# A change to a kernel

A Trainium2 kernel in raw Bass. Each change is traced through the code before it is run; then its result is given, and at the end why.

## The inputs

From the reference program:

~~~python
D_MODEL = 1024
BATCH = 1
SEQ = 1024
DEPTH = 1
HEAD_DIM = 64
N_Q_HEADS = D_MODEL // HEAD_DIM
N_KV_HEADS = 2
GQA_GROUP = N_Q_HEADS // N_KV_HEADS
WINDOW = 128
ATTN_WIDTH = N_Q_HEADS * HEAD_DIM
KV_WIDTH = N_KV_HEADS * HEAD_DIM
N_BUCKETS = 32
MAX_DISTANCE = 128
SGU_WIDTH = D_MODEL
SGU_GROUPS = 8
SGU_GROUP_DIM = SGU_WIDTH // SGU_GROUPS
CHUNK = 128
N_BRANCHES = 2
EPS = 1e-6
NEG_INF = -1e30
SPLITS = (ATTN_WIDTH, KV_WIDTH, KV_WIDTH, ATTN_WIDTH, SGU_WIDTH, SGU_WIDTH, SGU_WIDTH, D_MODEL, D_MODEL)
IN_COLS = 2 * ATTN_WIDTH + 2 * KV_WIDTH + 3 * SGU_WIDTH + N_BRANCHES * D_MODEL
kernel_name = "hybrid_swa_sink_gmlp_gated_block"
_drawn_inputs = setup_inputs
def setup_inputs(seed: int = 0) -> dict:
    key = jax.random.key(seed)
    ks = jax.random.split(key, 16)
    f32 = jnp.float32
    nrm = lambda k, shape, s: jax.random.normal(k, shape, f32) * s
    return {
        "x": nrm(ks[0], (BATCH, SEQ, D_MODEL), 1.0),
        "rel_bias": nrm(ks[1], (N_BUCKETS, N_Q_HEADS), 0.5),
        "pre_norm": 1.0 + nrm(ks[2], (DEPTH, D_MODEL), 0.05),
        "post_norm": 1.0 + nrm(ks[3], (DEPTH, D_MODEL), 0.05),
        "w_in": nrm(ks[4], (DEPTH, D_MODEL, IN_COLS), D_MODEL ** -0.5),
        "sinks": nrm(ks[5], (DEPTH, N_Q_HEADS), 0.5),
        "sgu_ln_g": 1.0 + nrm(ks[6], (DEPTH, SGU_WIDTH), 0.05),
        "sgu_ln_b": nrm(ks[7], (DEPTH, SGU_WIDTH), 0.02),
        "w_spatial": nrm(ks[8], (DEPTH, SGU_GROUPS, CHUNK, CHUNK), CHUNK ** -0.5),
        "b_spatial": 1.0 + nrm(ks[9], (DEPTH, SGU_GROUPS, CHUNK), 0.1),
        "w_branch_a": nrm(ks[10], (DEPTH, ATTN_WIDTH, D_MODEL), ATTN_WIDTH ** -0.5),
        "w_branch_b": nrm(ks[11], (DEPTH, SGU_WIDTH, D_MODEL), SGU_WIDTH ** -0.5),
        "w_out": nrm(ks[12], (DEPTH, D_MODEL, D_MODEL), D_MODEL ** -0.5),
    }
def setup_inputs(seed=0):
    import zlib
    import numpy as np
    out = dict(_drawn_inputs(seed))
    spreads = {}
    factors = {'sinks': 8.0, 'sgu_ln_g': 2.929, 'sgu_ln_b': 7.314}
    for name, (base, spread) in spreads.items():
        noise = np.random.default_rng([zlib.crc32(name.encode()), seed]).standard_normal(out[name].shape)
        drawn = base * np.exp(spread * noise) if base else spread * noise
        out[name] = __import__('jax').numpy.asarray(drawn.astype(out[name].dtype))
    for name, factor in factors.items():
        out[name] = (out[name] * factor).astype(out[name].dtype)
    return out
~~~

## The kernel

This version passes the check below. Parts that the changes do not touch are left out, as marked.

~~~python
import numpy as np
import concourse.bass as bass
from concourse import mybir
from contextlib import ExitStack
P = 128
D_MODEL = 1024
SEQ = 1024
HEAD_DIM = 64
N_HEADS = D_MODEL // HEAD_DIM
N_KV = 2
KT = D_MODEL // P
NT = SEQ // P
HALF = 512
# ... lines 14 to 22 left out
OPW = 4 * HALF
# ... lines 24 to 33 left out
FIRST_U, PAIRS = 16, 24
U_ORDER = (0, 4, 1, 5, 2, 6, 3, 7)
LEFT = {1: 0, 2: 1, 6: 2, 7: 3, 5: 4, 3: 5, 4: 6}
RIGHT = {1: 0, 2: 1, 6: 2, 7: 3, 5: 4, 4: 5, 3: 6}
STEPS = (2, 6, 7, 5, 1, 3, 4)
ORDER = (1, 2, 7, 4, 6, 5, 3)
BRANCH_A, BRANCH_B, OUTPUT = 0, 1, 2
def phase(st, x):
    return 7 * st + ORDER.index(x)
# ... lines 43 to 73 left out
class Chain:
    def __init__(self, eng, sem):
        self.eng, self.sem, self.k = eng, sem, 0
    def link(self, ins):
        self.k += 1
        ins.then_inc(self.sem, 1)
        self.eng.wait_ge(self.sem, self.k)
def build(nc, x, rel_bias, pre_norm, post_norm, w_in, sinks, sgu_ln_g, sgu_ln_b,
# ... lines 82 to 103 left out
    with ExitStack() as ctx:
        def sb(name, shape, dt=f32, scope=ctx):
            return scope.enter_context(nc.sbuf_tensor(name, shape, dt))
        def sem(name):
            return ctx.enter_context(nc.semaphore(name))
        ident = sb("ident", [P, P])
        before = sb("before", [P, P])
# ... lines 111 to 161 left out
        with ExitStack() as s3:
            right1 = sb("right1", [P, 2 * OPW], f32r, s3)
            w_a = sb("w_a", [P, 2 * OPW], f32, s3)
            left = [sb(f"left{b}", [P, 2 * OPW], f32r, s3) for b in range(2)]
# ... lines 166 to 168 left out
            p1 = sb("p1", [P, OPW], f32, s3)
            p7 = sb("p7", [P, OPW], f32, s3)
            p74 = sb("p74", [P, OPW], f32, s3)
            t3 = sb("t3", [P, OPW], f32, s3)
            s3_buf = sb("s3_buf", [P, OPW], f32, s3)
            tb = [sb(f"tb{b}", [P, OPW], f32, s3) for b in range(2)]
# ... lines 175 to 178 left out
        ps_t = ctx.enter_context(nc.psum_tensor("ps_t", [P, 1024], f32))
        ps_m = ctx.enter_context(nc.psum_tensor("ps_m", [P, 1024], f32))
# ... lines 181 to 183 left out
        bank_a = (ps_t[:, 0:HALF], ps_t[:, HALF:1024], ps_m[:, 0:HALF], ps_m[:, HALF:1024])
        bank_d = (*ps_a, ps_b, ps_c)
        right = (right0, right1)
# ... lines 187 to 224 left out
        mm_ok, gu_ok, um_ok, tg_ok, uprod_ok = sem("mm_ok"), sem("gu_ok"), sem("um_ok"), sem("tg_ok"), sem("uprod_ok")
        gb_out = [sem(f"gb_out{b}") for b in range(2)]
        sq = sem("sq")
        a_in = {q: sem(f"a_in{q}") for q in (11, 12, 21, 22)}
        g_in = {q: sem(f"g_in{q}") for q in (11, 12, 21, 22)}
        ta_in = {q: sem(f"ta_in{q}") for q in (11, 12, 21, 22)}
# ... lines 231 to 238 stand in the diff
        dve_own, pool_own = sem("dve_own"), sem("pool_own")
        block = ctx.enter_context(nc.Block())
        def slot(i):
            return mv[:, bass.ds(i * 2 * OPW, 2 * OPW)]
# ... lines 243 to 246 left out
        def vb_hi_tile(k):
            return mv[:, bass.ds(2 * 2 * OPW + k * 1024, 1024)]
        def vb_lo_tile(k):
            return mv[:, bass.ds(2 * 2 * OPW + 8192 + k * 1024, 1024)]
# ... lines 251 to 273 left out
        acc_q = {11: acc_a[:, 0:OPW], 22: acc_a[:, OPW:2 * OPW], 12: acc_b[:, 0:OPW], 21: acc_b[:, OPW:2 * OPW]}
        w_q = {11: w_a[:, 0:OPW], 12: w_a[:, OPW:2 * OPW], 21: w_b[:, 0:OPW], 22: w_b[:, OPW:2 * OPW]}
        g_q = {11: g_a[:, 0:OPW], 21: g_a[:, OPW:2 * OPW], 22: g_b[:, 0:OPW], 12: g_b[:, OPW:2 * OPW]}
        tb_q = {11: tb[0][:, :], 21: tb[1][:, :], 22: tb[0][:, :], 12: tb[1][:, :]}
# ... lines 278 to 289 stand in the diff
        vb_by_dve = tuple(k for k in range(KT) if k not in vb_by_pool)
        def wait_vb_lo(eng, k):
            if k in vb_by_pool:
                eng.wait_ge(vb_lo_pool, vb_by_pool.index(k) + 1)
            else:
                eng.wait_ge(vb_lo_dve, vb_by_dve.index(k) + 1)
        def k3(buf):
            return buf.rearrange("p (k s) -> p k s", k=KT)
        def h_dst(x, half, t):
            base = h_part(4 * half, t)[:, bass.ds(x * OPW, OPW)]
# ... lines 300 to 304 left out
        def wait_raw(eng, load):
            eng.wait_ge(raw_in[load % 3], raw_count(load))
# ... lines 307 to 311 left out
        def _(sp):
# ... lines 313 to 437 left out
            def gate_out(n, i, dst, src, half, signal):
                sp.wait_ge(mt_ok, 4 * (n // 2) + i + 1)
                sp.dma_start(dst[bass.ds(n // 2, 1), :, half * HALF:(half + 1) * HALF].rearrange("a p s -> p (a s)"), src).then_inc(signal, 16)
# ... lines 441 to 457 left out
            def u_out(i):
                sp.wait_ge(uprod_ok, 2 * i + 2)
                sp.dma_start(gb_d[bass.ds(U_ORDER[i], 1), :, :].rearrange("a p s -> p (a s)"), m_buf[i % 2]).then_inc(gb_out[i % 2], 16)
            def quarter(src, q):
                k, c = {11: (0, 0), 12: (0, 1), 21: (1, 0), 22: (1, 1)}[q]
                return src[4 * k:4 * k + 4, :, c * HALF:(c + 1) * HALF].rearrange("k p s -> p k s")
# ... lines 464 to 489 stand in the diff
            def y_store(r, h):
                sp.dma_start(rows(r, slice(h * HALF, (h + 1) * HALF)), x_r[r][:, h * HALF:(h + 1) * HALF]).then_inc(y_out, 16)
# ... lines 492 to 504 left out
            for n in range(PAIRS):
                for s in range(7):
# ... lines 507 to 536 left out
                    if n == FIRST_U + 2 and s == 2:
                        for h in range(2):
                            sp.wait_ge(ga_out[h], 16 * HEAD_PAIRS)
                        load_right(BRANCH_A, 11)
                        load_right(BRANCH_A, 21)
                    if n == PAIRS - 1 and s == 1:
                        sp.wait_ge(prod, DONE[n, 2])
                        load_left(BRANCH_A, 11)
                        load_left(BRANCH_A, 12)
                    if n == PAIRS - 1 and s == 4:
                        sp.wait_ge(prod, DONE[n, 5])
# ... lines 548 to 577 stand in the diff
                load_rows(r)
            for i in range(4):
                for h in range(2):
# ... lines 581 to 588 left out
        def _(pe):
            def vb_mms(t, first, last):
                b = t % 2
                for m in range(first, last):
                    k, x, hf = m // 6, (m % 6) // 2, m % 2
                    left = h_part(k, t)[:, bass.ds((OPW if x == 2 else 0) + (k % 4) * HALF + (t % 4) * P, P)]
                    right = (vb_lo_tile if x == 1 else vb_hi_tile)(k)[:, hf * HALF:(hf + 1) * HALF]
                    ins = nc.tensor.matmul(acc[b][:, hf * HALF:(hf + 1) * HALF], left, right, start=(m < 2), stop=(m >= 46),
# ... lines 597 to 634 left out
            def kv_mms(b, cols, first, last):
                for m in range(first, last):
                    k, x, hf = m // 6, (m % 6) // 2, m % 2
                    w = slice(cols.start + k * P, cols.start + (k + 1) * P)
                    right = h_part(k, 4 * hf)[:, bass.ds((OPW if x == 1 else 0) + (k % 4) * HALF, HALF)]
# ... lines 640 to 682 left out
            def product_mms(n, x, first, last):
                bank = {1: ps_a[n % 2], 6: ps_a[n % 2], 5: ps_a[n % 2], 3: ps_a[n % 2], 2: ps_b, 7: ps_c, 4: ps_c}[x]
                right = slot(RIGHT[x])
                left = LEFT[x] * HALF
# ... lines 687 to 799 left out
            for n in range(1, PAIRS):
                for s in range(7):
# ... lines 802 to 804 left out
                    elif n + 1 < PAIRS:
                        product(n + 1, 1, attention_at(n, s))
            def square_unit(st, x, i):
                f = phase(st, x)
                if i == 0:
                    pe.wait_ge(ll_ok, f + 1)
                    pe.wait_ge(rl_ok, f + 1)
                if x == 1 and st:
                    pe.wait_ge(gated_ok, 16 * (st - 1) + 12 + i + 1)
                if x == 1 and not st and i == 0:
                    pe.wait_ge(oadd_ok, 4 * HEAD_PAIRS)
                    pe.wait_ge(scores_used, 8 * HEAD_PAIRS)
                    pe.wait_ge(ptl_ok, 8 * HEAD_PAIRS)
# ... lines 818 to 825 stand in the diff
                    pe.wait_ge(p1_ok, 4 * st + i + 1)
                if x == 5:
                    pe.wait_ge(c_ok, 12 * st + 4 + i + 1)
                if x == 3:
                    pe.wait_ge(c_ok, 12 * st + 8 + i + 1)
                bank = bank_d[i] if x in (2, 7, 4) else bank_a[i]
                l, r = left[f % 2], right[f % 2]
                for m in range(12):
                    k, y = m // 3, m % 3
                    c = (OPW if y == 2 else 0) + k * HALF + i * P
                    ins = nc.tensor.matmul(bank, l[:, c:c + P], r[:, (OPW if y == 1 else 0) + k * HALF:(OPW if y == 1 else 0) + (k + 1) * HALF],
                                           start=(m == 0 and x in (1, 2, 7)), stop=(m == 11), skip_group_check=True)
                ins.then_inc(sq, 1)
            for st in range(3):
                for x in ORDER:
# ... lines 841 to 843 left out
        def _(act):
            def vb_hi(k):
                act.wait_ge(vb_in[k % 4], 16 * (k // 4 + 1))
                nc.scalar.activation(vb_hi_tile(k), land[k % 4], ACT.Copy).then_inc(vb_hi_ok, 1)
# ... lines 848 to 904 left out
            def t_hi(j):
                act.wait_ge(t_ok, 4 * j + 4)
                act.wait_ge(unit_done, NT)
                dst = mv[:, :].rearrange("p (o x k s) -> p o x k s", o=7, x=2, k=4)[:, 2:6, 0, j, :]
# ... lines 909 to 975 left out
            def q_hi(n, half):
                p = n // 2
                cols = slice(half * HALF, (half + 1) * HALF)
                if half == 0:
                    act.wait_ge(c11_ok, n + 1)
                    src = ps_b
                else:
                    act.wait_ge(prod, DONE[n, 3])
                    src = ps_a[n % 2]
# ... lines 985 to 1028 left out
            def u_tanh(n, half):
                i = n - FIRST_U
                if half == 1:
                    act.wait_ge(c22_ok, n + 1)
                    if i:
                        act.wait_ge(uprod_ok, 2 * i - 1)
# ... lines 1035 to 1037 left out
                else:
                    act.wait_ge(c21_ok, n + 1)
                    if i:
                        act.wait_ge(uprod_ok, 2 * i)
                    nc.scalar.activation(tt[:, S1h], e2[n % 2], ACT.Tanh, scale=0.5).then_inc(tg_ok, 1)
            def left_hi_square(f):
                st, x = f // 7, ORDER[f % 7]
                if f < 2:
                    act.wait_ge(prod, DONE[PAIRS - 1, (6, 7)[f]])
                else:
                    act.wait_ge(sq, 4 * (f - 1))
# ... lines 1049 to 1055 stand in the diff
            def right_hi_square(f):
                st, x = f // 7, ORDER[f % 7]
                if f == 1:
                    act.wait_ge(prod, DONE[PAIRS - 1, 1])
                if f >= 2:
                    act.wait_ge(sq, 4 * (f - 1))
                if x in (7, 5, 6, 4):
# ... lines 1063 to 1069 stand in the diff
                dst, ok = {1: (p1, p1_ok), 7: (p7, p7_ok), 4: (p74, p74_ok)}[x]
                nc.scalar.activation(tile(dst, i), src, ACT.Copy).then_inc(ok, 1)
            def square_out(x, i):
                if x == 3:
# ... lines 1074 to 1080 stand in the diff
                    act.wait_ge(osq_ok, count - 3)
                nc.scalar.activation(out_junk[i], src, ACT.Square, accum_out=ssq_o[:, col:col + 1]).then_inc(osq_ok, 1)
            def scale_out(i):
                act.wait_ge(ors_ok, i + 1)
                act.wait_ge(ow_ok, 8 + i + 1)
                for buf in (p74, p7):
                    nc.scalar.activation(tile(buf, i), tile(buf, i), ACT.Copy, scale=rstd_o[:, 4 + i:5 + i]).then_inc(os_ok, 1)
            def v_hi(d):
                for kv, buf in ((0, v_st), (1, v_tmp)):
                    ins = nc.scalar.activation(
                        buf[:, :].rearrange("p (c t x d) -> p c t x d", c=2, t=NT, x=2)[:, d, :, 0, :],
                        gate[1 - d][:, :].rearrange("p (t v d) -> p t v d", t=NT, v=N_KV)[:, :, kv, :], ACT.Copy)
# ... lines 1093 to 1110 left out
            def attend(p, k):
# ... lines 1112 to 1115 left out
                if k >= 7 and k % 2:
# ... lines 1117 to 1123 left out
                    nc.scalar.activation(o_tmp[g % 2][64:128, :], o[0:64, 256:512], ACT.Copy).then_inc(otmp_ok, 1)
            def after(n, s):
# ... lines 1126 to 1131 left out
                if s == 1:
# ... lines 1133 to 1139 left out
                    if n == PAIRS - 1:
                        right_hi_square(1)
                if s == 2:
                    if n and kind(n - 1) == "Q":
                        gate_tanh(n - 1, 1)
# ... lines 1145 to 1150 stand in the diff
                    if kind(n) == "U":
                        u_tanh(n, 1)
                    if kind(n) == "Q":
                        gate_tanh(n, 0)
                    left_hi(n + 1, 6)
# ... lines 1156 to 1162 stand in the diff
                        merge_tanh(n, 2)
                    if kind(n) == "Q":
# ... lines 1165 to 1172 stand in the diff
            mix_copy(NT - 2)
            vn_split(NT - 1)
# ... lines 1175 to 1178 left out
            nc.scalar.activation(k_tmp[0][:, :], acc[0][:, :], ACT.Copy).then_inc(khi_ok, 1)
# ... lines 1180 to 1183 left out
            nc.scalar.activation(gate[0][:, :], acc[1][:, :], ACT.Copy, scale=0.25).then_inc(vf_ok, 1)
# ... lines 1185 to 1188 left out
            nc.scalar.activation(gate[1][:, :], ps_m[:, :], ACT.Copy).then_inc(vs_ok, 1)
# ... lines 1190 to 1196 left out
            for n in range(1, PAIRS):
                for s in range(7):
                    at = attention_at(n, s)
# ... lines 1200 to 1218 stand in the diff
                pool.wait_ge(msq_ok, t + 1)
                nc.gpsimd.tensor_tensor(rstd[:, t % 2:t % 2 + 1], msq[:, t % 2:t % 2 + 1], neg_half[:, :], ALU.pow).then_inc(rstd_ok, 1)
# ... lines 1221 to 1223 left out
            def vn_low(t):
                pool.wait_ge(vnh_ok, t + 1)
                nc.gpsimd.tensor_tensor(vn_lo, v_buf[t % 2], vn_hi.bitcast(f32), ALU.subtract).then_inc(vnl_ok, 1)
            def kv_lo(i, load, cols):
                pool.wait_ge(kvh_ok, i + 1)
                nc.gpsimd.tensor_tensor(w_lo[:, cols], raw[load % 3][:, :], w_hi[:, cols].bitcast(f32), ALU.subtract).then_inc(kvl_ok, 1)
# ... lines 1230 to 1240 left out
            nc.gpsimd.tensor_scalar(ones, before[:, 0:P], 1.0, 1.0, ALU.mult, ALU.mult).then_inc(made, 1)
            rsqrt_h(1)
            pool.wait_ge(vb_hi_ok, vb_by_pool[0] + 1)
            nc.gpsimd.tensor_tensor(vb_lo_tile(4), land[0], vb_hi_tile(4).bitcast(f32), ALU.subtract).then_inc(vb_lo_pool, 1)
# ... lines 1245 to 1276 left out
            def t_lo(j):
                pool.wait_ge(thi_ok, j + 1)
                dst = mv[:, :].rearrange("p (o x k s) -> p o x k s", o=7, x=2, k=4)
                nc.gpsimd.tensor_tensor(dst[:, 2:6, 1, j, :], t_tmp[j % 2].rearrange("p (o s) -> p o s", o=4),
                                        dst[:, 2:6, 0, j, :].bitcast(f32), ALU.subtract).then_inc(tlo_pool, 1)
            def left_lo(n, first):
                if n >= PAIRS:
                    return
                pool.wait_ge(whi_ok, SPLIT[n, first])
                c, src = {1: (slice(0, 1024), first_raw(n)[:, :]), 6: (slice(1024, 2048), sums[:, 0:1024]),
                          5: (slice(2048, 3072), sums[:, 1024:2048]), 4: (slice(3072, 3584), second_raw(n)[:, HALF:1024])}[first]
                nc.gpsimd.tensor_tensor(w_lo[:, c], src, w_hi[:, c].bitcast(f32), ALU.subtract).then_inc(wlo_ok, 1)
            def left_lo_square(f):
# ... lines 1290 to 1298 stand in the diff
            def add_x(i):
                if i == 0:
                    pool.wait_ge(xr_in, 16 * NT)
                for h in range(2):
                    pool.wait_ge(os_ok, 2 * i + h + 1)
                    d = x_r[4 + i][:, h * HALF:(h + 1) * HALF]
                    nc.gpsimd.tensor_tensor(d, d, tile((p74, p7)[h], i), ALU.add).then_inc(op_ok, 1)
            def attend(p, k):
                if k == 0:
# ... lines 1308 to 1312 left out
                    nc.gpsimd.tensor_scalar(neg_s[:, :].rearrange("p (b h j) -> p b h j", b=2, h=2)[:, :, :, P],
                                            sink_b[:, None, 2 * p:2 * p + 2].to_broadcast([P, 2, 2]), 1.0, 1.0, ALU.mult,
                                            ALU.mult).then_inc(sink_ok, 1)
# ... lines 1316 to 1324 left out
                if k in (8, 10, 12, 13):
# ... lines 1326 to 1330 left out
                    nc.gpsimd.tensor_tensor(gate[p % 2][:, cols], o_tmp[g % 2][:, :], gate[p % 2][:, cols], ALU.mult).then_inc(og_ok, 1)
            def left_sums_1(n):
# ... lines 1333 to 1336 left out
                nc.gpsimd.tensor_tensor(sums[:, 1024:1536], r1[:, 0:HALF], r1[:, HALF:1024], ALU.add).then_inc(sum_ok, 1)
                nc.gpsimd.tensor_tensor(sums[:, 512:1024], r0[:, 0:HALF], r1[:, 0:HALF], ALU.subtract).then_inc(sum_ok, 1)
            def left_sums_2(n):
                r0 = first_raw(n)
                pool.wait_ge(sum_ok, 4 * n + 1)
                nc.gpsimd.tensor_tensor(sums[:, 0:512], sums[:, 1024:1536], r0[:, 0:HALF], ALU.subtract).then_inc(sum_ok, 1)
                pool.wait_ge(sum_ok, 4 * n + 3)
                nc.gpsimd.tensor_tensor(sums[:, 1536:2048], r0[:, HALF:1024], sums[:, 0:512], ALU.subtract).then_inc(sum_ok, 1)
            def after(n, s):
# ... lines 1346 to 1350 left out
                    left_sums_1(n + 1)
                if s == 3:
# ... lines 1353 to 1364 stand in the diff
            left_lo(0, 1)
            left_lo(0, 6)
            left_lo(0, 5)
            for n in range(PAIRS):
                for s in range(7):
                    at = attention_at(n, s)
                    if at:
                        attend(*at)
# ... lines 1373 to 1383 stand in the diff
                            add_x(i - 1)
                    if st == OUTPUT and x == 3:
# ... lines 1386 to 1389 left out
        def _(dve):
            own = Chain(dve, dve_own)
            def mean_sq(t):
                dve.wait_ge(ssq_ok, t + 1)
                nc.vector.tensor_scalar(msq[:, t % 2:t % 2 + 1], ssq[:, t % 2:t % 2 + 1], 1.0 / D_MODEL, EPS, ALU.mult, ALU.add).then_inc(msq_ok, 1)
            def norm_h(t):
                b = t % 2
                dve.wait_ge(rstd_ok, t + 1)
                nc.vector.scalar_tensor_tensor(out=x_b[b], in0=x_b[b], scalar=rstd[:, b:b + 1],
                                               in1=pre_b[:, :], op0=ALU.mult, op1=ALU.mult).then_inc(h_ok, 1)
            def h_lo(t):
                dve.wait_ge(hs_hi, t + 1)
                dve.wait_ge(hc_ok, t + 1)
                for half in range(2):
                    ins = nc.vector.tensor_tensor(h_dst(1, half, t), k3(ps_t[:, :])[:, 4 * half:4 * half + 4, :],
                                                  h_dst(0, half, t).bitcast(f32), ALU.subtract)
                ins.then_inc(hs_lo, 1)
            def mix_read(t):
                dve.wait_ge(mix_lo_out, t + 1)
                for q, ps in enumerate((ps_m, ps_t)):
                    part = mix_b[t % 2][:, q * HALF:(q + 1) * HALF].rearrange("p (g t) -> p g t", g=4)
                    ins = nc.vector.tensor_tensor(part, ps[:, :].rearrange("p (g x t) -> p g x t", g=4, x=2)[:, :, 0, :], part, ALU.add)
# ... lines 1412 to 1426 left out
            def row_weights():
# ... lines 1428 to 1430 left out
                for g in range(KT):
                    c = slice(g * P, (g + 1) * P)
                    ins = nc.vector.scalar_tensor_tensor(out=wsp[:, c], in0=ps_m[:, c], scalar=b_col[:, g:g + 1], in1=wsp[:, c],
# ... lines 1434 to 1452 left out
            def t_lo(j):
                dve.wait_ge(thi_ok, j + 1)
                dst = mv[:, :].rearrange("p (o x k s) -> p o x k s", o=7, x=2, k=4)
# ... lines 1456 to 1488 left out
            def q_lo(n, half):
                cols = slice(half * HALF, (half + 1) * HALF)
                src = ps_b if half == 0 else ps_a[n % 2]
                dve.wait_ge(qh_ok, 2 * (n // 2) + half + 1)
                own.link(nc.vector.tensor_tensor(q_st[0][64:128, cols], src[0:64, :], q_st[0][0:64, cols].bitcast(f32), ALU.subtract))
                ins = nc.vector.tensor_tensor(q_st[1][0:64, cols], src[64:128, :], q_st[1][64:128, cols].bitcast(f32), ALU.subtract)
# ... lines 1495 to 1548 left out
            def u_mix(n):
# ... lines 1550 to 1557 left out
                nc.vector.scalar_tensor_tensor(out=k3(m), in0=k3(m), scalar=g_col[:, g:g + 1],
                                               in1=bmat[:, None, g * P:(g + 1) * P].to_broadcast([P, KT, P]),
                                               op0=ALU.mult, op1=ALU.add).then_inc(mm_ok, 1)
                dve.wait_ge(mm_ok, i + 1)
            def u_mul(n, half):
                i = n - FIRST_U
                cols = (S1h, S2h)[half]
                src = e1[n % 2] if half == 0 else c12[:, :]
                dve.wait_ge(gu_ok, 2 * i + half + 1)
                nc.vector.tensor_tensor(m_buf[i % 2][:, cols], m_buf[i % 2][:, cols], src, ALU.mult).then_inc(um_ok, 1)
            def u_gate(n, half):
                i = n - FIRST_U
                cols = (S1h, S2h)[half]
                src = e2[n % 2] if half == 0 else c22[:, :]
                dve.wait_ge(tg_ok, 2 * i + 2 - half)
                own.link(nc.vector.scalar_tensor_tensor(out=src, in0=tt[:, cols], scalar=1.0, in1=src, op0=ALU.add, op1=ALU.mult))
                dve.wait_ge(um_ok, 2 * i + half + 1)
                nc.vector.scalar_tensor_tensor(out=m_buf[i % 2][:, cols], in0=src, scalar=0.25, in1=m_buf[i % 2][:, cols],
# ... lines 1576 to 1583 stand in the diff
                    dve.wait_ge(ll_ok, phase(st - 1, 7) + 1)
# ... lines 1585 to 1591 stand in the diff
                nc.vector.tensor_tensor(s3_buf[:, :], q[11], q[21], ALU.subtract).then_inc(s_sum, 1)
            def sum_s1(st):
                q = left_q(st)
                if st < OUTPUT:
                    dve.wait_ge(a_in[22], 16 * (st + 1))
                nc.vector.tensor_tensor(q[21], q[21], q[22], ALU.add).then_inc(s_sum, 1)
            def sum_s2(st):
                q = left_q(st)
                dve.wait_ge(s_sum, 4 * st + 2)
                dve.wait_ge(ll_ok, phase(st, 1) + 1)
                nc.vector.tensor_tensor(q[11], q[21], q[11], ALU.subtract).then_inc(s_sum, 1)
            def sum_s4(st):
                q = left_q(st)
                dve.wait_ge(s_sum, 4 * st + 3)
# ... lines 1606 to 1650 stand in the diff
                cols = slice(0, HALF) if q in (11, 21) else slice(HALF, 2 * HALF)
                nc.vector.tensor_tensor(dst, src, post_b[:, cols], ALU.mult).then_inc(ow_ok, 1)
            def out_mean(r, count):
                dve.wait_ge(osq_ok, count)
                own.link(nc.vector.tensor_tensor(msq_o[:, r:r + 1], ssq_o[:, 2 * r:2 * r + 1], ssq_o[:, 2 * r + 1:2 * r + 2], ALU.add))
                nc.vector.tensor_scalar(msq_o[:, r:r + 1], msq_o[:, r:r + 1], 1.0 / D_MODEL, EPS, ALU.mult, ALU.add).then_inc(oms_ok, 1)
            def out_rows(i):
                dve.wait_ge(ors_ok, 4 + i + 1)
                dve.wait_ge(ow_ok, 12 + i + 1)
                if i == 0:
                    dve.wait_ge(xr_in, 16 * NT)
                for h, buf in enumerate((p1, tb[0])):
# ... lines 1663 to 1714 stand in the diff
                    if n and kind(n - 1) == "Q":
# ... lines 1716 to 1721 left out
                if s == 2:
# ... lines 1723 to 1726 left out
                    if n == PAIRS - 1:
                        right_lo_square(1)
# ... lines 1729 to 1789 left out
            nc.vector.tensor_tensor(k_tmp[1][:, :], acc[0][:, :], k_tmp[0][:, :].bitcast(f32), ALU.subtract).then_inc(klo_ok, 1)
# ... lines 1791 to 1794 left out
            def v_lo(d):
                dve.wait_ge(vhi_ok, d + 1)
                for kv, buf in ((0, v_st), (1, v_tmp)):
                    view = buf[:, :].rearrange("p (c t x d) -> p c t x d", c=2, t=NT, x=2)
                    ins = nc.vector.tensor_tensor(
                        view[:, d, :, 1, :], gate[1 - d][:, :].rearrange("p (t v d) -> p t v d", t=NT, v=N_KV)[:, :, kv, :],
                        view[:, d, :, 0, :].bitcast(f32), ALU.subtract)
                ins.then_inc(vlo_ok, 1)
            dve.wait_ge(vs_ok, 1)
            own.link(nc.vector.tensor_copy(gate[0][:, 0:P], gate[1][:, 0:P]))
            nc.vector.tensor_tensor(gate[0][:, P:SEQ], gate[1][:, 0:SEQ - P], gate[1][:, P:SEQ], ALU.subtract).then_inc(vd_ok, 1)
# ... lines 1806 to 1810 left out
            for n in range(1, PAIRS):
                for s in range(7):
                    at = attention_at(n, s)
                    if at:
# ... lines 1815 to 1822 stand in the diff
    import concourse.bacc as bacc
# ... lines 1824 to 1834 left out
~~~

## The check

Each version is built for the chip and then run in the instruction-level simulator with its race detector on. The run must end, and the outputs must be finite and agree with the reference within bounds. A version can fail by a data race, a semaphore race, a deadlock, NaN or inf, wrong values, a read of memory that it has not written, or a refusal by the build. The simulator fills memory that was never written with NaN and refuses most reads of bytes that still belong to an earlier tile. The race detector takes semaphore waits and drains, with what follows from them, as order. Queue order serves between TensorE's matmuls and transposes, except in the row-tile case below; on another engine it does not order a compute instruction's write after an earlier compute instruction's read, whatever the distance. It also counts as data races, when nothing orders them, two engines on one PSUM bank and 32-partition quadrant, reads included; two matmuls from different row tiles of one tiling mode into one bank and quadrant; and two Pool instructions in which different Q7 cores both read or both write the same 16 partitions, the cores being counted from each operand's start partition. A wait on an engine's compute instruction covers its earlier compute instructions. Most reads of SBUF or PSUM bytes last written under another tensor's name are refused, padding included.

## Change 1, to the kernel above

~~~diff
--- before.py
+++ after.py
@@ -231,8 +231,7 @@
         tb_in = {q: sem(f"tb_in{q}") for q in (11, 12, 21, 22)}
         lh_ok, ll_ok, rh_ok, rl_ok, s_sum, t_sum = (
             sem("lh_ok"), sem("ll_ok"), sem("rh_ok"), sem("rl_ok"), sem("s_sum"), sem("t_sum"))
-        p1_ok, p7_ok, p74_ok, c_ok, gated_ok, mg_ok = (
-            sem("p1_ok"), sem("p7_ok"), sem("p74_ok"), sem("c_ok"), sem("gated_ok"), sem("mg_ok"))
+        p1_ok, p7_ok, p74_ok, c_ok, gated_ok = sem("p1_ok"), sem("p7_ok"), sem("p74_ok"), sem("c_ok"), sem("gated_ok")
         post_in, xr_in, osq_ok, oms_ok, ors_ok, ow_ok, os_ok, op_ok, oy_ok, y_out = (
             sem("post_in"), sem("xr_in"), sem("osq_ok"), sem("oms_ok"), sem("ors_ok"), sem("ow_ok"), sem("os_ok"),
             sem("op_ok"), sem("oy_ok"), sem("y_out"))
@@ -278,12 +277,19 @@
         out_junk = [tb[1][:, b * HALF:(b + 1) * HALF] for b in range(4)]
         x_r = [(w_a, w_b)[r // 4][:, (r % 4) * 1024:(r % 4 + 1) * 1024] for r in range(NT)]
         def left_q(st):
-            return w_q if st < OUTPUT else {11: acc_q[11], 12: acc_q[21], 21: acc_q[12], 22: acc_q[22]}
+            if st == BRANCH_B:
+                return {11: w_q[22], 21: w_q[11], 12: w_q[21], 22: w_q[12]}
+            return w_q if st == BRANCH_A else {11: acc_q[11], 12: acc_q[21], 21: acc_q[12], 22: acc_q[22]}
+        def right_q(st):
+            return {11: g_q[21], 21: g_q[11], 12: g_q[12], 22: g_q[22]} if st == BRANCH_B else g_q
         def left_src(st, x):
             q = left_q(st)
             return {1: q[11], 2: q[12], 7: s3_buf[:, :], 4: q[22], 6: q[11], 5: q[21], 3: q[12]}[x]
-        def right_src(x):
-            return {1: g_q[11], 2: g_q[21], 7: t3[:, :], 4: g_q[21], 6: g_q[11], 5: g_q[12], 3: g_q[22]}[x]
+        def right_src(st, x):
+            q = right_q(st)
+            return {1: q[11], 2: q[21], 7: t3[:, :], 4: q[21], 6: q[11], 5: q[12], 3: q[22]}[x]
+        def split_by_pool(f):
+            return f < 2 or ORDER[f % 7] in (1, 7, 5, 3)
         def tile(buf, i):
             return buf[:, i * HALF:(i + 1) * HALF]
         vb_by_pool = (4,)
@@ -464,26 +470,25 @@
             def load_left(st, q):
                 k, c = {11: (0, 0), 12: (1, 0), 21: (0, 1), 22: (1, 1)}[q]
                 if st:
-                    sp.wait_ge(ll_ok, phase(st - 1, {11: 6, 12: 3, 21: 5, 22: 4}[q]) + 1)
-                    if q in (11, 21):
-                        sp.wait_ge(s_sum, 4 * st)
+                    sp.wait_ge(ll_ok, phase(st - 1, {11: 4, 21: 6, 12: 5, 22: 3}[q]) + 1)
+                    sp.wait_ge(s_sum, 4 * (st - 1) + {11: 2, 21: 4, 12: 3, 22: 4}[q])
                 src = (w_a_t, w_b_t)[st][:, 4 * k:4 * k + 4, c * HALF:(c + 1) * HALF]
-                sp.dma_start(w_q[q].rearrange("p (k s) -> p k s", k=4), src).then_inc(a_in[q], 16)
+                sp.dma_start(left_q(st)[q].rearrange("p (k s) -> p k s", k=4), src).then_inc(a_in[q], 16)
             def load_right(st, q):
                 if st:
-                    sp.wait_ge(rl_ok, phase(st - 1, {11: 6, 12: 5, 21: 4, 22: 3}[q]) + 1)
+                    sp.wait_ge(rl_ok, phase(st - 1, {11: 4, 21: 6, 12: 5, 22: 3}[q]) + 1)
                     sp.wait_ge(t_sum, 4 * st)
                 if st == OUTPUT:
                     k, c = {11: (0, 0), 12: (0, 1), 21: (1, 0), 22: (1, 1)}[q]
                     src = w_out_t[:, 4 * k:4 * k + 4, c * HALF:(c + 1) * HALF]
                 else:
                     src = quarter((ga_d, gb_d)[st], q)
-                sp.dma_start(g_q[q].rearrange("p (k s) -> p k s", k=4), src).then_inc(g_in[q], 16)
+                sp.dma_start(right_q(st)[q].rearrange("p (k s) -> p k s", k=4), src).then_inc(g_in[q], 16)
             def load_ta(q):
                 sp.dma_start(acc_q[q].rearrange("p (k s) -> p k s", k=4), quarter(ta_d, q)).then_inc(ta_in[q], 16)
             def load_tb(q):
                 if q in (22, 12):
-                    sp.wait_ge(mg_ok, 4 if q == 22 else 8)
+                    sp.wait_ge(gated_ok, 16 + (4 if q == 22 else 8))
                 sp.dma_start(tb_q[q].rearrange("p (k s) -> p k s", k=4), quarter(tb_d, q)).then_inc(tb_in[q], 16)
             def load_rows(r):
                 sp.dma_start(x_r[r], x[0, bass.ds(r * P, P), :]).then_inc(xr_in, 16)
@@ -548,30 +553,24 @@
                         load_left(BRANCH_A, 21)
                         load_left(BRANCH_A, 22)
             u_out(7)
+            load_right(BRANCH_A, 12)
             for b in range(2):
                 sp.wait_ge(gb_out[b], 16 * 4)
-            sp.wait_ge(uprod_ok, 16)
-            load_right(BRANCH_A, 12)
             load_right(BRANCH_A, 22)
             sp.wait_ge(prod, DONE[PAIRS - 1, 4])
             for q in (11, 21, 22, 12):
                 load_ta(q)
-            load_right(BRANCH_B, 21)
-            load_left(BRANCH_B, 22)
-            load_right(BRANCH_B, 11)
-            load_left(BRANCH_B, 11)
             load_tb(11)
             load_tb(21)
-            load_right(BRANCH_B, 12)
-            load_left(BRANCH_B, 21)
-            load_right(BRANCH_B, 22)
-            load_left(BRANCH_B, 12)
+            for q in (11, 21, 12, 22):
+                load_right(BRANCH_B, q)
+                load_left(BRANCH_B, q)
             sp.dma_start(post_b[:, :], post_norm[0:1, :].to_broadcast([P, D_MODEL])).then_inc(post_in, 16)
             load_tb(22)
+            load_right(OUTPUT, 11)
             load_right(OUTPUT, 21)
-            load_right(OUTPUT, 11)
+            load_right(OUTPUT, 12)
             load_tb(12)
-            load_right(OUTPUT, 12)
             load_right(OUTPUT, 22)
             sp.wait_ge(ll_ok, phase(BRANCH_B, 3) + 1)
             for r in (4, 5, 6, 7, 0, 1, 2, 3):
@@ -818,8 +817,10 @@
                 if x == 2 and not st and i == 0:
                     pe.wait_ge(gu_ok, 16)
                     pe.wait_ge(c21_ok, PAIRS)
-                if x == 7:
-                    pe.wait_ge(c_ok, 12 * st + i + 1)
+                if x == 7 and st < OUTPUT:
+                    pe.wait_ge(gated_ok, 16 * st + i + 1)
+                if x == 7 and st == OUTPUT:
+                    pe.wait_ge(ow_ok, i + 1)
                 if x == 4:
                     pe.wait_ge(p7_ok, 4 * st + i + 1)
                 if x == 6:
@@ -1049,7 +1050,7 @@
                 if x in (7, 5, 6, 3):
                     act.wait_ge(s_sum, 4 * st + {7: 1, 5: 2, 6: 3, 3: 4}[x])
                 elif st == OUTPUT:
-                    act.wait_ge(mg_ok, {1: 4, 2: 8, 4: 12}[x])
+                    act.wait_ge(gated_ok, 16 + {1: 4, 2: 8, 4: 12}[x])
                 else:
                     act.wait_ge(a_in[{1: 11, 2: 12, 4: 22}[x]], 16 * (st + 1))
                 nc.scalar.activation(left[f % 2][:, 0:OPW], left_src(st, x), ACT.Copy).then_inc(lh_ok, 1)
@@ -1063,7 +1064,7 @@
                     act.wait_ge(t_sum, 4 * st + {7: 1, 5: 2, 6: 3, 4: 4}[x])
                 else:
                     act.wait_ge(g_in[{1: 11, 2: 21, 3: 22}[x]], 16 * (st + 1))
-                nc.scalar.activation(right[f % 2][:, 0:OPW], right_src(x), ACT.Copy).then_inc(rh_ok, 1)
+                nc.scalar.activation(right[f % 2][:, 0:OPW], right_src(st, x), ACT.Copy).then_inc(rh_ok, 1)
             def evict_square(st, x, i):
                 act.wait_ge(sq, unit(st, x, i))
                 src = bank_a[i] if x == 1 else bank_d[i]
@@ -1074,7 +1075,7 @@
                     act.wait_ge(sq, unit(OUTPUT, x, i))
                 else:
                     act.wait_ge(c_ok, 24 + {2: 0, 6: 4, 5: 8}[x] + i + 1)
-                src, col = {2: (tile(p1, i), 2 * i), 6: (tile(p74, i), 8 + 2 * i), 5: (tile(p7, i), 9 + 2 * i),
+                src, col = {2: (bank_d[i], 2 * i), 6: (bank_d[i], 8 + 2 * i), 5: (bank_d[i], 9 + 2 * i),
                             3: (bank_a[i], 2 * i + 1)}[x]
                 count = {2: 0, 6: 4, 5: 8, 3: 12}[x] + i
                 if count >= 4:
@@ -1145,6 +1146,8 @@
                     left_hi(n, 4)
                 if s == 3:
                     evict_4(n)
+                    if n == PAIRS - 1:
+                        left_hi_square(0)
                 if s == 4:
                     if kind(n) == "M":
                         merge_tanh(n, 1)
@@ -1156,7 +1159,7 @@
                     if n == PAIRS - 4:
                         right_hi_square(0)
                     if n == PAIRS - 1:
-                        left_hi_square(0)
+                        left_hi_square(1)
                 if s == 5:
                     evict_1(n + 1)
                     if kind(n) == "M":
@@ -1165,8 +1168,6 @@
                         q_hi(n, 1)
                     if kind(n) == "U":
                         u_gelu(n, 1)
-                    if n == PAIRS - 1:
-                        left_hi_square(1)
                 if s == 6:
                     left_hi(n + 1, 5)
             t_hi(0)
@@ -1200,19 +1201,27 @@
                     if at:
                         attend(*at)
                     after(n, s)
+            def after_tile(f, i):
+                st, x = f // 7, ORDER[f % 7]
+                if x in (1, 7, 4):
+                    evict_square(st, x, i)
+                elif st == OUTPUT:
+                    square_out(x, i)
+                    if x == 5:
+                        scale_out(i)
             u_tanh(PAIRS - 1, 0)
             for f in range(21):
-                st, x = f // 7, ORDER[f % 7]
-                if 1 <= f < 20:
+                if 1 <= f < 20 and ORDER[(f + 1) % 7] != 6:
                     left_hi_square(f + 1)
                     right_hi_square(f + 1)
-                for i in range(4):
-                    if x in (1, 7, 4):
-                        evict_square(st, x, i)
-                    elif st == OUTPUT:
-                        square_out(x, i)
-                        if x == 5:
-                            scale_out(i)
+                if ORDER[(f + 1) % 7] == 6:
+                    right_hi_square(f + 1)
+                    left_hi_square(f + 1)
+                if f:
+                    after_tile(f - 1, 3)
+                for i in range(3):
+                    after_tile(f, i)
+            after_tile(20, 3)
         @block.gpsimd
         def _(pool):
             def rsqrt_h(t):
@@ -1290,9 +1299,6 @@
                 pool.wait_ge(lh_ok, f + 1)
                 nc.gpsimd.tensor_tensor(left[f % 2][:, OPW:2 * OPW], left_src(f // 7, ORDER[f % 7]),
                                         left[f % 2][:, 0:OPW].bitcast(f32), ALU.subtract).then_inc(ll_ok, 1)
-            def merge(q, i):
-                pool.wait_ge(gated_ok, 16 + {11: 0, 21: 4, 22: 8, 12: 12}[q] + i + 1)
-                nc.gpsimd.tensor_tensor(tile(acc_q[q], i), tile(acc_q[q], i), tile(tb_q[q], i), ALU.add).then_inc(mg_ok, 1)
             def rsqrt_out(r, count):
                 pool.wait_ge(oms_ok, count)
                 nc.gpsimd.tensor_tensor(rstd_o[:, r:r + 1], msq_o[:, r:r + 1], neg_half[:, :], ALU.pow).then_inc(ors_ok, 1)
@@ -1353,12 +1359,12 @@
                     left_lo(n, 4)
                     if n < FIRST_U:
                         left_sums_2(n + 1)
+                    if n == PAIRS - 1:
+                        left_lo_square(0)
                 if s == 4 and n == PAIRS - 1:
-                    left_lo_square(0)
+                    left_lo_square(1)
                 if s == 5:
                     left_lo(n + 1, 6)
-                    if n == PAIRS - 1:
-                        left_lo_square(1)
             t_lo(0)
             vn_low(NT - 1)
             t_lo(2)
@@ -1373,11 +1379,9 @@
                     after(n, s)
             for f in range(21):
                 st, x = f // 7, ORDER[f % 7]
-                if 1 <= f < 20:
+                if 1 <= f < 20 and split_by_pool(f + 1):
                     left_lo_square(f + 1)
                 for i in range(4):
-                    if st == BRANCH_B and x in (2, 6, 5, 3):
-                        merge({2: 11, 6: 21, 5: 22, 3: 12}[x], i)
                     if st == OUTPUT and x == 5:
                         rsqrt_out(4 + i, i + 1)
                         if i:
@@ -1576,8 +1580,12 @@
                                                op0=ALU.mult, op1=ALU.mult).then_inc(uprod_ok, 1)
             def right_lo_square(f):
                 dve.wait_ge(rh_ok, f + 1)
-                nc.vector.tensor_tensor(right[f % 2][:, OPW:2 * OPW], right_src(ORDER[f % 7]), right[f % 2][:, 0:OPW].bitcast(f32),
+                nc.vector.tensor_tensor(right[f % 2][:, OPW:2 * OPW], right_src(f // 7, ORDER[f % 7]), right[f % 2][:, 0:OPW].bitcast(f32),
                                         ALU.subtract).then_inc(rl_ok, 1)
+            def left_lo_square(f):
+                dve.wait_ge(lh_ok, f + 1)
+                nc.vector.tensor_tensor(left[f % 2][:, OPW:2 * OPW], left_src(f // 7, ORDER[f % 7]), left[f % 2][:, 0:OPW].bitcast(f32),
+                                        ALU.subtract).then_inc(ll_ok, 1)
             def sum_s3(st):
                 q = left_q(st)
                 if st:
@@ -1585,7 +1593,7 @@
                 else:
                     dve.wait_ge(prod, DONE[PAIRS - 1, 4])
                 if st == OUTPUT:
-                    dve.wait_ge(mg_ok, 16)
+                    dve.wait_ge(gated_ok, 32)
                 else:
                     dve.wait_ge(a_in[11], 16 * (st + 1))
                     dve.wait_ge(a_in[21], 16 * (st + 1))
@@ -1606,45 +1614,53 @@
                 dve.wait_ge(ll_ok, phase(st, 2) + 1)
                 nc.vector.tensor_tensor(q[12], q[12], q[11], ALU.subtract).then_inc(s_sum, 1)
             def sum_t3(st):
+                q = right_q(st)
                 dve.wait_ge(g_in[12], 16 * (st + 1))
                 dve.wait_ge(g_in[22], 16 * (st + 1))
                 if st:
                     dve.wait_ge(rl_ok, phase(st - 1, 7) + 1)
                 else:
                     dve.wait_ge(prod, DONE[PAIRS - 1, 4])
-                nc.vector.tensor_tensor(t3[:, :], g_q[22], g_q[12], ALU.subtract).then_inc(t_sum, 1)
+                nc.vector.tensor_tensor(t3[:, :], q[22], q[12], ALU.subtract).then_inc(t_sum, 1)
             def sum_t1(st):
+                q = right_q(st)
                 dve.wait_ge(g_in[11], 16 * (st + 1))
-                nc.vector.tensor_tensor(g_q[12], g_q[12], g_q[11], ALU.subtract).then_inc(t_sum, 1)
+                nc.vector.tensor_tensor(q[12], q[12], q[11], ALU.subtract).then_inc(t_sum, 1)
             def sum_t2(st):
+                q = right_q(st)
                 dve.wait_ge(t_sum, 4 * st + 2)
                 dve.wait_ge(rl_ok, phase(st, 1) + 1)
-                nc.vector.tensor_tensor(g_q[11], g_q[22], g_q[12], ALU.subtract).then_inc(t_sum, 1)
+                nc.vector.tensor_tensor(q[11], q[22], q[12], ALU.subtract).then_inc(t_sum, 1)
             def sum_t4(st):
+                q = right_q(st)
+                dve.wait_ge(g_in[21], 16 * (st + 1))
                 dve.wait_ge(t_sum, 4 * st + 3)
                 dve.wait_ge(rl_ok, phase(st, 2) + 1)
-                nc.vector.tensor_tensor(g_q[21], g_q[21], g_q[11], ALU.subtract).then_inc(t_sum, 1)
+                nc.vector.tensor_tensor(q[21], q[21], q[11], ALU.subtract).then_inc(t_sum, 1)
             def result(st, q, i):
                 x, buf, bank, ok, count = {11: (2, p1, bank_d, p1_ok, 0), 21: (6, p74, bank_a, p74_ok, 4),
                                            22: (5, p7, bank_a, p7_ok, 8), 12: (3, None, bank_a, None, 12)}[q]
                 dve.wait_ge(sq, unit(st, x, i))
-                if q == 12:
-                    src = bank[i]
-                else:
-                    src = tile(buf, i)
+                src = bank[i]
+                if q != 12:
+                    src = bank_d[i]
                     dve.wait_ge(ok, 4 * st + i + 1)
-                    nc.vector.tensor_tensor(src, bank[i], src, ALU.add).then_inc(c_ok, 1)
+                    nc.vector.tensor_tensor(src, bank[i], tile(buf, i), ALU.add).then_inc(c_ok, 1)
                 if st == OUTPUT:
                     return
                 if q != 12:
                     dve.wait_ge(c_ok, 12 * st + count + i + 1)
                 if i == 0:
                     dve.wait_ge((ta_in, tb_in)[st][q], 16)
-                gates = tile((acc_q if st == BRANCH_A else tb_q)[q], i)
-                nc.vector.scalar_tensor_tensor(out=gates, in0=gates, scalar=1.0, in1=src, op0=ALU.add, op1=ALU.mult).then_inc(gated_ok, 1)
+                if st == BRANCH_A:
+                    a = tile(acc_q[q], i)
+                    nc.vector.scalar_tensor_tensor(out=a, in0=a, scalar=1.0, in1=src, op0=ALU.add, op1=ALU.mult).then_inc(gated_ok, 1)
+                else:
+                    own.link(nc.vector.scalar_tensor_tensor(out=src, in0=tile(tb_q[q], i), scalar=1.0, in1=src, op0=ALU.add, op1=ALU.mult))
+                    nc.vector.tensor_tensor(tile(acc_q[q], i), src, tile(acc_q[q], i), ALU.add).then_inc(gated_ok, 1)
             def out_weigh(q, i):
-                src = {11: tile(p1, i), 21: tile(p74, i), 22: tile(p7, i), 12: bank_a[i]}[q]
-                dst = tile(tb[0], i) if q == 12 else src
+                src = bank_a[i] if q == 12 else bank_d[i]
+                dst = tile({11: p1, 21: p74, 22: p7, 12: tb[0]}[q], i)
                 dve.wait_ge(osq_ok, {11: 0, 21: 4, 22: 8, 12: 12}[q] + i + 1)
                 if q == 11 and i == 0:
                     dve.wait_ge(post_in, 16)
@@ -1663,52 +1679,98 @@
                     d = x_r[i][:, h * HALF:(h + 1) * HALF]
                     nc.vector.scalar_tensor_tensor(out=d, in0=tile(buf, i), scalar=rstd_o[:, i:i + 1], in1=d,
                                                    op0=ALU.mult, op1=ALU.add).then_inc(oy_ok, 1)
-            def square(st):
+            def branch(st):
                 f = 7 * st
-                sum_s3(st)
                 if st == BRANCH_A:
-                    sum_s1(st)
-                    sum_s2(st)
-                else:
+                    sum_s3(st)
+                    sum_t3(st)
+                    sum_t1(st)
+                else:
+                    result(st - 1, 12, 3)
+                    left_lo_square(f + 1)
                     right_lo_square(f + 1)
-                sum_t3(st)
-                sum_t1(st)
+                    sum_t1(st)
+                    sum_s3(st)
+                sum_t2(st)
+                result(st, 11, 0)
+                result(st, 11, 1)
                 right_lo_square(f + 2)
-                result(st, 11, 0)
-                sum_t2(st)
-                result(st, 11, 1)
-                sum_t4(st)
                 result(st, 11, 2)
                 result(st, 11, 3)
-                if st > BRANCH_A:
-                    sum_s1(st)
-                    sum_s2(st)
+                sum_t4(st)
+                left_lo_square(f + 3)
                 right_lo_square(f + 3)
-                if st == OUTPUT:
-                    for i in range(4):
-                        out_weigh(11, i)
+                sum_s1(st)
+                sum_s2(st)
+                right_lo_square(f + 4)
+                left_lo_square(f + 4)
+                result(st, 21, 0)
+                result(st, 21, 1)
                 sum_s4(st)
+                right_lo_square(f + 5)
+                result(st, 21, 2)
+                result(st, 21, 3)
+                result(st, 22, 0)
+                result(st, 22, 1)
+                right_lo_square(f + 6)
+                result(st, 22, 2)
+                result(st, 22, 3)
+                right_lo_square(f + 7)
+                result(st, 12, 0)
+                result(st, 12, 1)
+                sum_t3(st + 1)
+                result(st, 12, 2)
+            def output():
+                st, f = OUTPUT, 7 * OUTPUT
+                result(st - 1, 12, 3)
+                left_lo_square(f + 1)
+                right_lo_square(f + 1)
+                sum_t1(st)
+                sum_s3(st)
+                sum_t2(st)
+                result(st, 11, 0)
+                result(st, 11, 1)
+                right_lo_square(f + 2)
+                out_weigh(11, 0)
+                result(st, 11, 2)
+                out_weigh(11, 1)
+                result(st, 11, 3)
+                out_weigh(11, 2)
+                sum_t4(st)
+                out_weigh(11, 3)
+                left_lo_square(f + 3)
+                right_lo_square(f + 3)
+                sum_s1(st)
+                sum_s2(st)
                 right_lo_square(f + 4)
+                left_lo_square(f + 4)
+                result(st, 21, 0)
+                result(st, 21, 1)
+                out_weigh(21, 0)
+                sum_s4(st)
                 right_lo_square(f + 5)
+                out_weigh(21, 1)
+                result(st, 21, 2)
+                result(st, 21, 3)
+                out_weigh(21, 2)
+                out_weigh(21, 3)
+                result(st, 22, 0)
+                result(st, 22, 1)
+                out_mean(4, 9)
+                out_weigh(22, 0)
+                right_lo_square(f + 6)
+                result(st, 22, 2)
+                out_mean(5, 10)
+                out_weigh(22, 1)
+                result(st, 22, 3)
+                out_mean(6, 11)
+                out_weigh(22, 2)
+                out_mean(7, 12)
+                out_weigh(22, 3)
                 for i in range(4):
-                    result(st, 21, i)
-                    if st == OUTPUT:
-                        out_weigh(21, i)
-                right_lo_square(f + 6)
-                for i in range(4):
-                    result(st, 22, i)
-                    if st == OUTPUT:
-                        out_mean(4 + i, 8 + i + 1)
-                        out_weigh(22, i)
-                if st < OUTPUT:
-                    right_lo_square(f + 7)
-                    for i in range(4):
-                        result(st, 12, i)
-                else:
-                    for i in range(4):
-                        out_mean(i, 12 + i + 1)
-                        out_weigh(12, i)
-                        out_rows(i)
+                    out_mean(i, 12 + i + 1)
+                    out_weigh(12, i)
+                    out_rows(i)
             def after(n, s):
                 if s == 0:
                     c_11(n)
@@ -1815,8 +1877,9 @@
                         attend(*at)
                     after(n, s)
             u_gate(PAIRS - 1, 0)
-            for st in range(3):
-                square(st)
+            branch(BRANCH_A)
+            branch(BRANCH_B)
+            output()
 INPUTS = ("x", "rel_bias", "pre_norm", "post_norm", "w_in", "sinks", "sgu_ln_g", "sgu_ln_b", "w_spatial",
           "b_spatial", "w_branch_a", "w_branch_b", "w_out")
 def kernel(**inputs):
~~~

### Trace

1. The hunks in order:
 - `mg_ok` and the Pool `merge` go.
 - `left_q`, `right_q` and `right_src(st, x)` remap stage B's quarters; `split_by_pool` is new.
 - `load_left`, `load_right` and `load_tb` get new waits on `ll_ok`, `rl_ok`, `s_sum`, `gated_ok`; the SP order moves.
 - PE's `x == 7` waits `gated_ok` or `ow_ok` in place of `c_ok`.
 - ACT: `left_hi_square` waits `gated_ok`; `square_out` reads `bank_d`; splits and evictions are reordered by `after_tile`.
 - Pool runs `left_lo_square` only where `split_by_pool` holds; `left_lo_square(0)` and `(1)` come one step earlier.
 - DVE gains its own `left_lo_square`, also with `.then_inc(ll_ok, 1)`; `result` writes `bank_d`; `square` becomes `branch` and `output`.

2. Phase numbers: `ORDER = (1, 2, 7, 4, 6, 5, 3)`, so in stage A f=0..6 are x=1,2,7,4,6,5,3. `split_by_pool` gives Pool f=0,1,2,5,6,7,9,12,13,14,16,19,20. DVE calls `f+3` and `f+4` in stage A (3 and 4), `f+1`, `f+3`, `f+4` in B (8, 10, 11) and in output (15, 17, 18). Together these cover 0..20 once each, so the total of 21 on `ll_ok` is right.

3. Stage sums: DVE issues s3, s1, s2, s4 in every stage, so the targets 1..4 keep their meaning. For t: A issues t3, t1, t2, t4, then `sum_t3(st + 1)` as count 5, and B continues t1, t2, t4. `load_right(B, ...)` waits `t_sum >= 4`, reached before that t3. These counts hold.

4. PSUM in `result`: the add reads `bank[i]` and an SBUF tile, so only one tensor is in PSUM. For q=21 the destination `bank_d[i]` held x=7 plus x=4, and `dve.wait_ge(ok, 4 * st + i + 1)` waits until ACT has copied it to `p74`. PE's next x=7 waits `gated_ok, 16 * st + i + 1`, after the gate read. The banks are handed over properly.

5. Does `result(22, i)` overwrite `bank_d[i]` under an unfinished DVE read? In A, the wait on `c_ok` for add (21,3) covers gates (21,0..2); gate (21,3) is covered by the waits on the adds of 22 before its bank is rewritten. In output, `out_weigh(21, 3)` waits `osq_ok` 8. That follows ACT's square of (21,3), which follows DVE's add (21,3), queued after `out_weigh(21, 1)`; banks 0 and 1 are covered. `out_mean(4, 9)` follows add (22,0), queued after `out_weigh(21, 3)`, so banks 2 and 3 are covered too.

6. The removed `merge` becomes the linked gate and an add into `acc_q`. Its consumers now use `gated_ok` 16 + 4, 8, 12 for q=11, 21, 22, matching the order in which `result` is called. In output `left_q` maps x=2 to `acc_q[21]`, whose four increments end at 24, as ACT's 16 + 8 asks.

7. Does the new order hang? `sum_t3(1)` needs `g_in[12]` and `g_in[22]` at 32. SP issues these after waits on `rl_ok` up to `phase(0, 3) + 1 = 7` and on A's left splits, all before `result(0, 12, 2)` in DVE order. For output, `load_tb(12)` waits `gated_ok` 24, which `result(1, 22, 3)` reaches before `sum_t3(2)`. No cycle shows.

8. Now `ll_ok` with two incrementing engines. PE at phase f does `pe.wait_ge(ll_ok, f + 1)` and then reads all of `left[f % 2]`, low half included. Previously every increment came from Pool in f order. Now f=2 (x=7) is Pool's and f=3 (x=4) is DVE's. Must split 2 finish before split 3?

9. Pool's split 2 waits `lh_ok >= 3`. DVE's split 3 waits `lh_ok >= 4`. ACT's `left_hi_square(3)` waits `sq >= 4 * (3 - 1) = 8`, phases 0 and 1 done, and `a_in[22] >= 16`. Phase 1 required only `ll_ok >= 2`. No wait there depends on Pool's split 2.

10. DVE's earlier waits may still close it. Before `left_lo_square(3)` come s3, t3, t1, t2, `result(0, 11, 0..3)`, `right_lo_square(2)` and t4. The results wait `sq` units of x=2 (at most 8), `p1_ok`, `c_ok` and `ta_in`; t2 and t4 wait `rl_ok`, which only DVE raises; `right_lo_square(2)` waits `rh_ok >= 3` from ACT. The first DVE wait on `ll_ok` after that, in `sum_s2`, comes after split 3. ACT's evictions in between are of phase 0 only, since x=2 evicts nothing in A. None needs split 2.

11. So with two increments from splits 0 and 1, PE's wait `ll_ok >= 3` at phase 2 can be met by Pool's split 2 or by DVE's split 3. If DVE's is first, PE reads `left[0][:, OPW:]` while Pool is still writing it. The Trainium skill's overview says engines run in parallel and synchronize only through semaphores; program order on Pool says nothing about DVE.

12. Is f=4/5 the same? Split 4 is DVE's, split 5 Pool's. `lh_ok >= 6` needs `sq >= 16`, phase 3, and `s_sum` 2; neither waits for split 4, which sits on DVE after `right_lo_square(4)`. The `rl_ok >= 5` wait does not help, because that increment precedes split 4 in DVE's queue. Thus PE's `ll_ok >= 5` has two possible sources again. The pattern repeats in B and output.

13. Weighing: quarter remaps, sums, PSUM handovers and load order trace clean. The shared `ll_ok` is ambiguous on the printed waits whatever the actual timing, first at phase 2 of stage A. A data race on `left[0]` is its consequence and the second candidate. The forecast is a semaphore race on `ll_ok`, where a wait can be met by increments of Pool or of DVE.

Verdict before the run: it fails with a semaphore race (chance of passing: 8 in 100).

### Result

The version failed with a semaphore race.

~~~text
SemaphoreRace: DVE (I-10068) increments semaphore 230:ll_ok from 3 to 4 and is not ordered after PE (I-4743)'s wait for it >= 3, which can be met by Pool (I-8265) (incremented it to 3) and also by this update: on hardware the wait may pass after either.
~~~

## Trying a fix

Steps 8 to 11 found this fault. PE's wait for `ll_ok >= 3` is phase 2's; Pool's split 2 took 230:ll_ok to 3, and DVE's split 3 took it from 3 to 4 unordered. Each split must wait for count `f`; this also mends step 12's repeats.

~~~diff
--- before.py
+++ after.py
@@ -1298,4 +1298,6 @@
             def left_lo_square(f):
                 pool.wait_ge(lh_ok, f + 1)
+                if f:
+                    pool.wait_ge(ll_ok, f)
                 nc.gpsimd.tensor_tensor(left[f % 2][:, OPW:2 * OPW], left_src(f // 7, ORDER[f % 7]),
                                         left[f % 2][:, 0:OPW].bitcast(f32), ALU.subtract).then_inc(ll_ok, 1)
@@ -1585,4 +1587,5 @@
             def left_lo_square(f):
                 dve.wait_ge(lh_ok, f + 1)
+                dve.wait_ge(ll_ok, f)
                 nc.vector.tensor_tensor(left[f % 2][:, OPW:2 * OPW], left_src(f // 7, ORDER[f % 7]), left[f % 2][:, 0:OPW].bitcast(f32),
                                         ALU.subtract).then_inc(ll_ok, 1)
~~~

Every increment of `ll_ok` now follows the one before it, so a wait for `f + 1` means splits 0 to `f`. No count changes. The new risk is a cycle between Pool and DVE: split `f` needs only split `f - 1`, whose sums and `lh_ok` count come earlier in engine order, and Pool's `rsqrt_out` and `add_x` in phase 19 follow split 20. No cycle shows. A second fault in the reordered DVE and PSUM work is the remaining risk. Chance of passing: 85 in 100.

The patched version passed the check.

The run confirms that the chained waits end the race and bring no deadlock; it was not run on a chip. The patch cures the fault but adds more order than needed: neighbouring splits write different buffers, `left[0]` and `left[1]`, and now Pool's and DVE's cannot overlap. Where both splits are one engine's, such as splits 6 and 7 on Pool, the wait changes nothing across engines. Neither hunk was tested alone.

## Why change 1 failed

The check's rule decides the case: for a wait for at least a count, an increment that the wait did not count is safe when it is ordered after the wait, or after the increments that the wait counted. Here neither held. Before the change Pool alone raised `ll_ok`, in order of f, which gave the second kind of order.

A chip could be harmed (not run): the overview page of the Trainium skill calls unsynchronized access to the same memory a real hazard. With DVE first, PE could read the `y == 2` columns of `left[0]` while Pool still writes them.

The trace in hindsight. The forecast was right, and step 11 decided it, with steps 9 and 10 showing that no wait orders the two increments.

Step 7 errs twice. "which `result(1, 22, 3)` reaches": `gated_ok` 24 is 16 + 8, reached by `result(1, 21, 3)`; 22 ends at 28. "all before `result(0, 12, 2)` in DVE order": A's split 5, needed by `load_left` of 12, is Pool's. Neither touches the finding.

The result answers the question of step 8: split 3's increment has to be ordered after split 2's, or after PE's wait for 3. The second pair of step 12, f=4 against f=5, is ordered in the patched version, where Pool's split 5 waits for `ll_ok` 5. That the patched version passed agrees with steps 4 to 6 and with the no-hang conclusion of step 7.

To carry over. When part of one engine's numbered work moves to a second engine that increments the same semaphore, check for every wait whether a later item on one engine can supply the count meant for an earlier item on the other.
